# A change to a kernel

A Trainium2 kernel in raw Bass. Each change is traced through the code before it is run; then its result is given, and at the end why.

## The inputs

From the reference program:

~~~python
D_MODEL = 1024
BATCH = 1
SEQ = 256
DEPTH = 2
GRID_W = 64
CTX_LEN = 256
N_HEADS = 16
N_KV_HEADS = 4
HEAD_DIM = 64
GROUP = N_HEADS // N_KV_HEADS
ROPE_THETA = 10000.0
Q_BLOCK = 128
CONV_WIDTH = 3
SC_WIDTH = D_MODEL
DN_HEADS = 8
DN_DIM = 128
DN_CHUNK = 64
D_FF = 2816
N_BRANCH = 3
N_SUB = 3
EPS = 1e-6
ATT_Q = N_HEADS * HEAD_DIM
ATT_KV = N_KV_HEADS * HEAD_DIM
DN_W = DN_HEADS * DN_DIM
BRANCH_W = ATT_Q
SPLIT_SIZES = (ATT_Q, ATT_KV, ATT_KV, SC_WIDTH, SC_WIDTH, SC_WIDTH, 3 * DN_W, DN_W, DN_HEADS, DN_HEADS, DN_HEADS, DN_HEADS, N_BRANCH * D_MODEL)
D_IN_PROJ = ATT_Q + 2 * ATT_KV + 3 * SC_WIDTH + 4 * DN_W + 4 * DN_HEADS + N_BRANCH * D_MODEL
kernel_name = 'hybrid_dit_gqa_shortconv_gdn_macaron'
_drawn_inputs = setup_inputs
def setup_inputs(seed: int = 0) -> dict:
    key = jax.random.key(seed)
    ks = jax.random.split(key, 24)
    f32 = jnp.float32
    D = D_MODEL
    def nrm(k, shape, scale):
        return jax.random.normal(k, shape, f32) * scale
    dt = jnp.exp(jax.random.uniform(ks[17], (DEPTH, 2, DN_HEADS), f32, math.log(1e-3), math.log(1e-1)))
    return {
        'x': nrm(ks[0], (BATCH, SEQ, D), 1.0),
        'c': nrm(ks[1], (BATCH, D), 1.0),
        'ctx': nrm(ks[2], (BATCH, CTX_LEN, D), 1.0),
        'c_ctx': nrm(ks[3], (D,), 1.0),
        'w_ada': nrm(ks[4], (DEPTH, D, 3 * N_SUB * D), 0.5 * D ** -0.5),
        'b_ada': nrm(ks[5], (DEPTH, 3 * N_SUB * D), 0.02),
        'norm_g': 1.0 + nrm(ks[6], (DEPTH, N_SUB, D), 0.05),
        'ffn_w1': nrm(ks[7], (DEPTH, 2, D, D_FF), D ** -0.5),
        'ffn_w3': nrm(ks[8], (DEPTH, 2, D, D_FF), D ** -0.5),
        'ffn_w2': nrm(ks[9], (DEPTH, 2, D_FF, D), D_FF ** -0.5),
        'w_in': nrm(ks[10], (DEPTH, D, D_IN_PROJ), D ** -0.5),
        'b_in': nrm(ks[11], (DEPTH, D_IN_PROJ), 0.02),
        'q_norm_g': 1.0 + nrm(ks[12], (DEPTH, HEAD_DIM), 0.05),
        'k_norm_g': 1.0 + nrm(ks[13], (DEPTH, HEAD_DIM), 0.05),
        'sc_conv': nrm(ks[14], (DEPTH, CONV_WIDTH, SC_WIDTH), CONV_WIDTH ** -0.5),
        'dn_conv': nrm(ks[15], (DEPTH, CONV_WIDTH, 3 * DN_W), CONV_WIDTH ** -0.5),
        'dn_a_log': jnp.log(jax.random.uniform(ks[16], (DEPTH, 2, DN_HEADS), f32, 1.0, 16.0)),
        'dn_dt_bias': dt + jnp.log(-jnp.expm1(-dt)),
        'dn_norm_g': 1.0 + nrm(ks[18], (DEPTH, DN_DIM), 0.05),
        'w_br': nrm(ks[19], (DEPTH, N_BRANCH, BRANCH_W, D), BRANCH_W ** -0.5),
        'w_out': nrm(ks[20], (DEPTH, D, D), D ** -0.5),
        'final_norm_g': 1.0 + nrm(ks[21], (D,), 0.05),
    }
def setup_inputs(seed=0):
    import zlib
    import numpy as np
    out = dict(_drawn_inputs(seed))
    spreads = {}
    factors = {'ctx': 2.742, 'b_in': 4.514, 'q_norm_g': 8.0, 'k_norm_g': 8.0, 'dn_norm_g': 7.252}
    for name, (base, spread) in spreads.items():
        noise = np.random.default_rng([zlib.crc32(name.encode()), seed]).standard_normal(out[name].shape)
        drawn = base * np.exp(spread * noise) if base else spread * noise
        out[name] = __import__('jax').numpy.asarray(drawn.astype(out[name].dtype))
    for name, factor in factors.items():
        out[name] = (out[name] * factor).astype(out[name].dtype)
    return out
~~~

## The kernel

This version passes the check below. Parts that the changes do not touch are left out, as marked.

~~~python
from contextlib import ExitStack, contextmanager
import numpy as np
import concourse.bass as bass
from concourse import mybir
D = 1024
KT = D // 128
SEQ, CTX = 256, 256
T = CTX + SEQ
TC = T // 128
DEPTH = 2
HD = 64
NH, NKV = 16, 4
DNH = 8
# ... lines 14 to 21 left out
ODN, OG, OAB, OGZ = 4608, 7680, 8704, 8736
D_IN = 11808
V_KV = 0
V_Q = 4
V_QG, V_KG = 12, 13
V_HEAD = 14
HV = 13
V_CONV = V_HEAD + DNH * HV
CV = 6
V_GZ = V_CONV + KT * CV
V_NG = V_GZ + 24
V_DNG = V_NG + 24
V_ADA = V_DNG + 1
NVL = V_ADA + 72
V_FG = 2 * NVL
V_C = V_FG + KT
NV = V_C + 2 * KT
C_ID, C_OFF, C_ONE, C_SEL = 0, 128, 256, 384
# ... lines 40 to 53 left out
def plan():
    at, blk = {}, 0
    def take(key, nblocks):
        nonlocal blk
        at[key] = (blk, blk)
        blk += nblocks
    groups, steps = LEADS, []
    def ride(key, n):
        nonlocal groups
        at[key] = (groups, n)
        for i in range(n):
            steps.append((groups + i, blk + i, i == 0 and key[-1] == 0))
        groups += n
    for l in range(DEPTH):
        for f in range(2):
            for p, tiles in enumerate(PIECES):
                n = tiles // 2
                ride(("rides", l, f, p), n if (f == 0 or (l == 0 and p == 0)) else 0)
                take(("up", l, f, p), n)
                take(("down", l, f, p), 2)
            if f == 0:
# ... lines 75 to 85 stand in the diff
    at["blocks"] = blk
# ... lines 87 to 92 stand in the diff
                free = (max(b + 1, 1), 2 + k)
            else:
                free = (b + 2, 2 * k)
    at["ada_loads"] = loads
    return at
def build(nc, stream, h_in, vecs_in, rows_in, wab_in, consts_in, gcd, out):
    f32, f32r = mybir.dt.float32, mybir.dt.float32r
    ALU, ACT, AX = mybir.AluOpType, mybir.ActivationFunctionType, mybir.AxisListType
    ds = bass.ds
    P = plan()
    NB = P["blocks"]
    ctx = ExitStack()
    with ctx:
# ... lines 106 to 113 left out
        uh = sb("uh", [128, KT, T], f32r)
        ul = sb("ul", [128, KT, T], f32r)
        bh = sb("bh", [128, KT, T], f32r)
        bl = sb("bl", [128, KT, T], f32r)
        m = sb("m", [128, KT * T])
        cst = sb("cst", [128, NC])
        vec = sb("vec", [128, NV])
# ... lines 121 to 125 left out
        adaw = sb("ada_raw", [128, 2, 1024])
# ... lines 127 to 140 left out
        bank = [ctx.enter_context(nc.psum_tensor(f"bank{i}", [128, 512], f32)) for i in range(8)]
        wab = m[:, 0:KT * 32]
        m3 = m[:, :].rearrange("p (k t) -> p k t", k=KT)
        ident = cst[:, C_ID:C_ID + 128]
# ... lines 145 to 177 left out
        AT = m[:, 2048:3072].rearrange("p (d t) -> p d t", d=2)
        IT = m[:, 3072:4096].rearrange("p (d t) -> p d t", d=2)
# ... lines 180 to 185 stand in the diff
        asq, ars = s_(4096, 512), s_(4608, 512)
        asw, ax = s_(5120, 512), s_(5632, 512)
# ... lines 188 to 196 left out
        hi_ready, lo_ready, panel_done = sem("hi_ready"), sem("lo_ready"), sem("panel_done")
        pair_done = [sem("pair_done0"), sem("pair_done1")]
# ... lines 199 to 216 left out
        E = {n: sem(n) for n in (
            "hv_ready", "hb_ready", "hgc_ready", "pre_ready", "tap_ready", "conv_ready", "silu_ready", "hsq_ready",
            "l2_sum", "l2_var", "l2_rstd", "kn_ready", "qn_ready", "k_turned", "v_turned", "ktok_ready", "vtok_ready",
            "gram", "kq_sum", "kq_ready", "gs_ready", "dm_ready", "dt_ready", "eg_ready", "qt_ready", "it_ready",
            "at_ready", "atr_ready", "a_turned", "l_ready", "pm_ready", "q_sum", "qi_sum", "qtr_ready",
            "x_ready", "xt_ready", "lx_sum", "sm_ready", "xf_sum", "xf_ready",
# ... lines 223 to 225 left out
        A = {n: sem(n) for n in (
            "a_x", "a_sq", "a_sum", "a_var", "a_rstd", "a_norm", "a_swap", "a_done", "a_vx", "a_vturn", "a_vtok",
            "s_sum", "s_max", "s_exp", "s_scaled", "s_turned", "s_pt", "s_pv", "att_hi", "att_low")}
        C = {n: sem(n) for n in ("c_vec", "c_p4", "c_out", "c_hi", "c_ready", "br_gate", "mh_ready", "mx_ready")}
        out_ready, out_stored = sem("out_ready"), sem("out_stored")
        block = ctx.enter_context(nc.Block())
        class Steps:
# ... lines 233 to 240 left out
            def loop(self, start, stop, per):
                base, self.k = self.base + self.k, 0
                with self.eng.Fori(start, stop) as i:
                    self.base = base + (i - start) * per
                    yield i
                    assert self.k == per, (self.k, per)
                self.base, self.k = base + (stop - start) * per, 0
# ... lines 248 to 250 left out
        def have(eng, s, n):
            eng.wait_ge(s, n + 1)
# ... lines 253 to 260 left out
        def lead(l, j):
            if j == 1:
                return P[("ada1", l, 0)][0]
            g0, rides = P[("rides", l, j // 2, 0)]
# ... lines 265 to 371 left out
        def _(act):
            steps = Steps(act, act_step)
            def split(B, j):
                if isinstance(B, int) and B >= NB:
                    return
                act.wait_ge(raw_in[j], 16 * (B + 1))
                if not (isinstance(B, int) and B == 0):
                    act.wait_ge(panel_done, 4 * (B - 1) + j + 1)
                act.activation(whi[:, j, :], raw[:, j, :], ACT.Copy).then_inc(hi_ready, 1)
# ... lines 381 to 463 left out
                    def step(i, first):
                        B, G, n0 = B0 + i, G0 + i, tile0 + 2 * i
                        if rides and first:
                            ada_evac(g0)
                        for k in range(2):
                            split(B + 1, 2 * k)
                            if rides and k and not first:
                                ada_evac(g0 + i)
                            act.wait_ge(panel_done, 4 * B + 2 * k + 1)
                            have(act, pair_done[k], G)
                            act.activation(sil[:, k, c0:T], bank[2 * k][:, c0:T], ACT.Silu).then_inc(sil_ready, 1)
                            split(B + 1, 2 * k + 1)
                            have(act, pair_done[k], G + 1)
                            act.activation(bh[:, ds(2 * i + k, 1), c0:T].rearrange("p a t -> p (a t)"), hbuf[:, k, c0:T],
                                           ACT.Copy).then_inc(hid_hi, 1)
# ... lines 479 to 557 left out
            def output_and_front(l, b, output, front):
                c0 = CTX if l == DEPTH - 1 else 0
                o, f = l * DNH + b - 1, l * DNH + b
                def low_a(d):
                    act.wait_ge(E["at_ready"], 2 * f + d + 1)
                    act.activation(ATr[:, d, :], AT[:, d, :], ACT.Copy).then_inc(E["atr_ready"], 1)
# ... lines 564 to 583 left out
            def head(l, b, follow):
# ... lines 585 to 588 left out
                for v in range(7):
                    for d in range(2):
# ... lines 591 to 600 left out
                        if follow and at == 2:
                            prep_in(l, b, 1)
                        if follow and at == 3:
                            load_rows(l, b)
# ... lines 605 to 613 stand in the diff
                            split(B + 1, 0)
                        if follow and at == 9:
                            prep_in(l, b, 2)
                            prep_tap(l, b, 2)
                        if follow and at == 10:
                            prep_silu(l, b, 1)
                        if at == 11:
                            split(B + 1, 1)
                        if at == 12:
# ... lines 623 to 628 stand in the diff
                    prep_rsqrt(l, b, 1)
                    decays(l, b)
                    gate_in(l, b)
                output_and_front(l, b, True, follow)
            def heads(l):
                B0 = P[("head", l)][0]
# ... lines 635 to 640 left out
                act.sem_inc(pair_done[0], 1)
# ... lines 642 to 662 left out
                split(B0 + 1, 2)
                with steps.loop(1, DNH - 1, 3) as b:
# ... lines 665 to 696 stand in the diff
            def norm_k(l, k):
                wait(act, A["a_done"], 10 * l + k)
                qk_norm(10 * l + k, kT[:, k, :], 0)
            def qk_norm(na, x, c0):
                act.wait_ge(A["a_x"], na + 1)
                act.activation(asq[:, c0:T], x[:, c0:T], ACT.Square).then_inc(A["a_sq"], 1)
# ... lines 703 to 722 stand in the diff
                na = 10 * l + 2
                log_exp()
                for j in range(8):
                    B = P[("q", l)][0] + j // 4
                    act.wait_ge(panel_done, 4 * B + j % 4 + 1)
                    act.wait_ge(A["a_norm"], na + j - 1)
                    bias_in(j % 4, L + V_Q + j, axs[j % 2], c0)
                    act.wait_ge(A["a_x"], na + j + 1)
# ... lines 731 to 735 left out
                pairs, n0 = att_pairs(l), att_pairs_before(l)
                N = len(pairs)
                def evac_pt(n):
                    for a in range(2):
                        act.wait_ge(A["s_turned"], 2 * (n0 + n) + a + 1)
                        act.activation(PT[:, a, :], bank[6 + a][:, :], ACT.Copy).then_inc(A["s_pt"], 1)
                def out_high(n):
                    if last_of(pairs, n):
                        j = pairs[n][0]
                        act.wait_ge(A["s_pv"], n0 + n + 1)
                        act.activation(bh[:, j, c0:T], bank[j % 2][:, c0:T], ACT.Copy).then_inc(A["att_hi"], 1)
                for n, (j, kind) in enumerate(pairs):
                    for a in range(2):
                        act.wait_ge(A["s_max"], 2 * (n0 + n) + a + 1)
                        if n >= 2:
                            act.wait_ge(A["s_turned"], 2 * (n0 + n - 2) + a + 1)
# ... lines 752 to 764 left out
            def conv(l):
                B0, G0 = P[("conv", l)]
                c0 = CTX if l == DEPTH - 1 else 0
                with steps.loop(0, 2, 0) as i:
                    B = B0 + 3 * i
                    n0 = 8 * l + 4 * i
                    for t in range(4):
                        q = 3 * t
                        split(B + q // 4 + 1, q % 4)
                        act.wait_ge(panel_done, 4 * B + q + 1)
                        act.wait_ge(C["c_vec"], 2 * l + i + 1)
                        have(act, C["c_out"], n0 + t)
                        act.activation(c4[:, c0:T], bank[q % 4][:, c0:T], ACT.Identity,
                                       bias=cvec[:, t * CV:t * CV + 1]).then_inc(C["c_p4"], 1)
# ... lines 779 to 781 left out
                        act.activation(bh[:, ds(4 * i + t, 1), c0:T].rearrange("p a t -> p (a t)"), cz[:, t % 2, c0:T],
                                       ACT.Copy).then_inc(C["c_hi"], 1)
            def project_out(l):
                B0, G0 = P[("out", l)]
                c0 = CTX if l == DEPTH - 1 else 0
                act.wait_ge(panel_done, 4 * B0 - 1)
                have(act, pair_done[1], G0 - 1)
                for t in range(KT):
                    if t >= KT - 2:
                        have(act, pair_done[t % 2], G0)
                    act.activation(uh[:, t, c0:T], m3[:, t, c0:T], ACT.Copy).then_inc(C["mh_ready"], 1)
# ... lines 793 to 800 left out
            for l in range(DEPTH):
# ... lines 802 to 807 left out
                ffn(l, 0)
# ... lines 809 to 815 stand in the diff
                conv(l)
                branch(l, 2)
# ... lines 818 to 823 left out
        def _(dve):
            steps = Steps(dve, dve_step)
            stt = dve.scalar_tensor_tensor
            def split(B, j):
                if isinstance(B, int) and B >= NB:
                    return
                dve.wait_ge(hi_ready, 4 * B + j + 1)
                dve.tensor_tensor(wlo[:, j, :], raw[:, j, :], whi[:, j, :].bitcast(f32), ALU.subtract).then_inc(lo_ready, 1)
            for s in (*pair_done, mod_ready, E["head_ready"], C["c_out"]):
                dve.sem_inc(s, 1)
            dve.memset(cstat[:, :, :], 0.0).then_inc(setup_dve, 1)
            def ada_mod(g, l, local):
                have(dve, ada_turned, g + 1)
                b0 = l * NVL + V_ADA + 4 * local
                bias = vec[:, ds(b0, 4)].rearrange("p (a b) -> p a b", b=1).broadcast_to([128, 4, 2])
# ... lines 839 to 844 left out
            def gates(l, j):
# ... lines 846 to 934 left out
                    def step(i, first):
                        B, G, n0 = B0 + i, G0 + i, tile0 + 2 * i
                        for k in range(2):
                            split(B + 1, 2 * k)
                            if rides and first and k == 0:
                                ada_mod(g0 + i, g0 // ADA_GROUPS, (g0 % ADA_GROUPS) + i)
                            dve.wait_ge(sil_ready, n0 + k + 1)
                            dve.wait_ge(panel_done, 4 * B + 2 * k + 2)
                            dve.tensor_tensor(hbuf[:, k, c0:T], sil[:, k, c0:T], bank[2 * k + 1][:, c0:T],
                                              ALU.mult).then_inc(pair_done[k], 1)
                            split(B + 1, 2 * k + 1)
                            dve.wait_ge(hid_hi, n0 + k + 1)
                            dve.tensor_tensor(bl[:, ds(2 * i + k, 1), c0:T].rearrange("p a t -> p (a t)"), hbuf[:, k, c0:T],
                                              bh[:, ds(2 * i + k, 1), c0:T].rearrange("p a t -> p (a t)").bitcast(f32),
                                              ALU.subtract).then_inc(hid_ready, 1)
                        if rides and not first:
                            ada_mod(g0 + i, g0 // ADA_GROUPS, (g0 % ADA_GROUPS) + i)
# ... lines 952 to 1067 left out
            def output_and_front(l, b, output, front):
# ... lines 1069 to 1077 left out
                def first_level(d):
                    dve.wait_ge(E["a_turned"], 2 * f + d + 1)
# ... lines 1080 to 1084 left out
                if front:
                    if output:
                        dve.wait_ge(E["vn_ready"], 8 * o + 8)
                    dve.tensor_copy(hb[:, :], tab[:, ds(b, 1), :].rearrange("p a n -> p (a n)")).then_inc(E["hb_ready"], 1)
# ... lines 1089 to 1093 left out
                if front:
                    dve.wait_ge(E["gram"], f + 1)
                    dve.tensor_tensor(c4d(Gs), c4d(bank[4][:, :]), bc(cst[:, C_OFF:C_OFF + 128], TC, 128), ALU.mult).then_inc(E["gs_ready"], 1)
# ... lines 1097 to 1100 left out
                    if output:
                        split(P[("head", l)][0] + b + 1, 2)
                    first_level(0)
                if output:
                    dve.wait_ge(E["on_rstd"], o + 1)
                    stt(out=eo[:, 0, c0:T], in0=bank[6][:, c0:T], scalar=vec[:, l * NVL + V_DNG:l * NVL + V_DNG + 1],
# ... lines 1107 to 1114 stand in the diff
            def head(l, b, follow):
                B = P[("head", l)][0] + b
                o = l * DNH + b - 1
                if follow:
# ... lines 1119 to 1137 left out
                for d in range(2):
                    dve.wait_ge(E["q_sum"], 14 * o + 12 + d + 1)
                    dve.tensor_tensor(c4d(XT[:, d, :]), bc(ident, TC, 128), c4d(bank[4 + d][:, :]), ALU.subtract).then_inc(E["xt_ready"], 1)
                    if d == 0:
                        split(B + 1, 1)
                if follow:
                    decay(l, b, 1)
                for d in range(2):
                    dve.wait_ge(E["lx_sum"], 2 * o + d + 1)
# ... lines 1147 to 1152 stand in the diff
                dve.wait_ge(E["it_ready"], 2 * o + 2)
                for s in range(TC):
# ... lines 1155 to 1170 left out
                    if s < TC - 1:
                        for d in range(2):
                            c = chunk(d, s)
                            dve.wait_ge(E["ds_sum"], 6 * o + 2 * s + d + 1)
                            if s == 0:
                                dve.tensor_copy(St[:, 0, d, :], state_bank(d, follow)).then_inc(E["s_ready"], 1)
                            else:
# ... lines 1178 to 1183 stand in the diff
                B0 = P[("head", l)][0]
                if l == 0:
# ... lines 1186 to 1204 left out
                split(B0 + 1, 2)
                with steps.loop(1, DNH - 1, HSTEPS) as b:
# ... lines 1207 to 1213 stand in the diff
                dve.tensor_tensor(ul[:, t, c0:T], m3[:, t, c0:T], uh[:, t, c0:T].bitcast(f32), ALU.subtract).then_inc(C["mx_ready"], 1)
            def branch(l, r):
# ... lines 1216 to 1239 stand in the diff
                            steps.do(dve.tensor_tensor(hbuf[:, k, c0:T], sil[:, k, c0:T], bank[2 * k + 1][:, c0:T], ALU.mult))
                            steps.sync()
                            dve.tensor_tensor(mt, mt, hbuf[:, k, c0:T], ALU.add).then_inc(pair_done[k], 1)
                        split(B + 1, 2 * k + 1)
                    if rides:
# ... lines 1245 to 1260 stand in the diff
                if panel is not None:
                    split(*panel)
                dve.wait_ge(A["a_rstd"], na + 1)
                stt(out=dst[:, c0:T], in0=x[:, c0:T], scalar=vec[:, gcol:gcol + 1], in1=ars[:, c0:T],
                    op0=ALU.mult, op1=ALU.mult).then_inc(A["a_norm"], 1)
                dve.wait_ge(A["a_swap"], na + 1)
                steps.do(dve.tensor_tensor(asw[:, 0:256], bank[5][:, 0:256], cst[:, C_SIN:C_SIN + 256], ALU.mult))
                steps.do(dve.tensor_tensor(asw[:, 256:512], dst[:, CTX:T], cst[:, C_COS:C_COS + 256], ALU.mult))
                steps.sync()
                dve.tensor_tensor(dst[:, CTX:T], asw[:, 0:256], asw[:, 256:512], ALU.add).then_inc(A["a_done"], 1)
            def attention(l):
                c0 = CTX if l == DEPTH - 1 else 0
                L = l * NVL
# ... lines 1274 to 1277 left out
                pairs, n0 = att_pairs(l), att_pairs_before(l)
                N = len(pairs)
                def out_low(n):
                    if last_of(pairs, n):
# ... lines 1282 to 1285 left out
                        if j == 6:
                            dve.wait_ge(A["att_low"], 8 * l + 7)
                            dve.sem_inc(pair_done[0], 2)
                for n, (j, kind) in enumerate(pairs):
                    w = 1 if kind else 2
                    for a in range(2):
                        st = 16 * (n % 2) + 8 * a
                        dve.wait_ge(A["s_sum"], 2 * (n0 + n) + a + 1)
# ... lines 1294 to 1297 left out
                    for a in range(2):
                        st = 16 * (n % 2) + 8 * a
                        dve.wait_ge(A["s_exp"], 2 * (n0 + n) + a + 1)
# ... lines 1301 to 1312 left out
            def conv(l):
# ... lines 1314 to 1320 left out
                with steps.loop(0, 2, 4 * 4 - 2) as i:
                    B = B0 + 3 * i
                    n0 = 8 * l + 4 * i
# ... lines 1324 to 1400 left out
        def _(pe):
            mm = pe.matmul
            def panel(B, j, xh, xl, c0, kts=KT, ready=None, lo=0, hi=None):
                hi = 3 * kts if hi is None else hi
                if lo == 0:
                    pe.wait_ge(lo_ready, 4 * B + j + 1)
                w = lambda t, a: a[:, j, 128 * t:128 * t + 128]
                for n in range(lo, hi):
                    t, r = n // 3, n % 3
                    if ready is not None and r == 0:
                        pe.wait_ge(ready[0], ready[1] + t + 1)
                    a, x = ((whi, xh), (whi, xl), (wlo, xh))[r]
                    last = mm(bank[j][:, c0:T], w(t, a), x[:, t, c0:T], start=n == 0, stop=n == 3 * kts - 1)
                if hi == 3 * kts:
                    last.then_inc(panel_done, 1)
# ... lines 1416 to 1479 left out
            def ffn(l, f, n):
                c0 = CTX if l == DEPTH - 1 and f == 1 else 0
                tile0 = (2 * l + f) * FT
                for p, tiles in enumerate(PIECES):
                    B0, G0 = P[("up", l, f, p)]
                    g0, rides = P[("rides", l, f, p)]
                    def step(i, first):
                        B, G = B0 + i, G0 + i
                        if first and n == 0:
                            first_panels(B, G, (0,) * 4, 0, OPENING)
                            ada_pair(g0, 0)
                            first_panels(B, G, (0,) * 4, 0, FIRST[1] + FIRST[2])
                            ada_pair(g0, 1)
                            first_panels(B, G, (0,) * 4, 0, FIRST[3])
                            ada_turn(g0)
                            return
                        if first:
                            for order in FIRST:
                                first_panels(B, G, (c0,) * 4, n, order)
                            if rides:
                                ada_turn(g0 + i)
                            return
                        for j in range(4):
                            pair_free(G, j)
                            panel(B, j, uh, ul, c0)
                            if rides and j % 2 == 0:
                                ada_pair(g0 + i, j // 2)
                        if rides:
                            ada_turn(g0 + i)
# ... lines 1509 to 1549 left out
            def projections(l, b, issued, follow):
                B0, G0 = P[("head", l)]
                c0 = CTX if l == DEPTH - 1 else 0
# ... lines 1553 to 1566 stand in the diff
                return project
            def output_and_front(l, b, output, front, project):
                B0, G0 = P[("head", l)]
                c0 = CTX if l == DEPTH - 1 else 0
                cs = [c for c in range(TC) if 128 * c >= c0]
# ... lines 1572 to 1592 left out
                pe.wait_ge(E["qn_ready"], f + 1)
# ... lines 1594 to 1598 left out
                for d in range(2):
# ... lines 1600 to 1606 left out
                    last.then_inc(E["a_turned"], 1)
# ... lines 1608 to 1610 left out
            def head(l, b, follow):
                c0 = CTX if l == DEPTH - 1 else 0
                project = projections(l, b, 48, follow)
# ... lines 1614 to 1653 left out
                project(3)
                for d in range(2):
                    pe.wait_ge(E["x_ready"], 2 * o + d + 1)
                    pe.wait_ge(E["sm_ready"], 2 * o + d + 1)
                    for c in range(TC):
# ... lines 1659 to 1664 stand in the diff
                        for d in range(2):
# ... lines 1666 to 1672 stand in the diff
                            pe.wait_ge(E["xf_ready"], 2 * o + d + 1)
                            r = vtok[:, sl(c)]
                        else:
# ... lines 1676 to 1682 stand in the diff
                            pe.wait_ge(E["vd_ready"], 6 * o + 2 * s + d + 1)
                            if not follow and d == 1:
                                pe.wait_ge(E["vn_ready"], 8 * o + 2 * s + d + 1)
                            mm(state_bank(d, follow), ktok[:, sl(c)], vd[:, d, :], start=True, stop=True).then_inc(E["ds_sum"], 1)
                    for d in range(2):
# ... lines 1688 to 1696 left out
                            first[0] = False
# ... lines 1698 to 1707 stand in the diff
                mm(bank[at + n][:, a:T], ones, hsq[:, n, a:T], start=True, stop=True).then_inc(E["l2_sum"], 1)
            def heads(l, n):
                B0, G0 = P[("head", l)]
# ... lines 1711 to 1729 left out
                pe.transpose(bank[7][0:64, 256:384], SM[:, 896:960], ident).then_inc(gct_turned, 1)
                panel(B0, 3, uh, ul, c0s[3], lo=12)
                have(pe, mod_ready, g + 1)
                project = projections(l, 0, 96, True)
# ... lines 1734 to 1737 left out
                output_and_front(l, 0, False, True, project)
                with pe.Fori(1, DNH - 1) as b:
                    head(l, b, True)
                head(l, DNH - 1, True)
                head(l, DNH, False)
# ... lines 1743 to 1749 stand in the diff
                if rides:
                    for i in range(4):
                        for j in range(4):
                            if (i, j) == (0, 1):
                                for s, n in ready:
                                    have(pe, s, n)
                            if (i, j) != (0, 0):
                                pair_free(G0 + i, j)
                                panel(B0 + i, j, *((uh, ul) if j % 2 == 0 else (bh, bl)), c0)
                            if j % 2 == 0:
                                ada_pair(g0 + i, j // 2)
                        ada_turn(g0 + i)
                    return
# ... lines 1763 to 1770 stand in the diff
                        else:
                            qk_swap(10 * l + j // 2, kT[:, j // 2, :])
                else:
                    for j in range(4):
                        if j == 1:
                            for s, n in ready:
                                have(pe, s, n)
# ... lines 1778 to 1784 stand in the diff
            def qk_sum(na, c0):
# ... lines 1786 to 1790 left out
            def v_turn(l):
# ... lines 1792 to 1798 stand in the diff
                pe.wait_ge(A["a_vtok"], 2 * l + 2)
                na = 10 * l + 2
                B0, G0 = P[("q", l)]
                for j in range(10):
                    B, at = B0 + j // 4, j % 4
                    if j < 8:
                        if j < 4:
                            pair_free(G0, at)
                        else:
                            pe.wait_ge(A["a_x"], na + j - 3)
# ... lines 1809 to 1818 left out
                pairs, n0 = att_pairs(l), att_pairs_before(l)
                N = len(pairs)
                def scores(n):
                    j, kind = pairs[n]
                    q, p = q_tile(j), j // 4
                    if n >= 2:
                        pe.wait_ge(A["s_exp"], 2 * (n0 + n - 1))
# ... lines 1826 to 1834 left out
                def turn(n):
                    for a in range(2):
                        pe.wait_ge(A["s_scaled"], 2 * (n0 + n) + a + 1)
# ... lines 1838 to 1877 left out
            pe.sem_inc(ada_turned, 1)
# ... lines 1879 to 1886 left out
                ada_turn(g)
# ... lines 1888 to 1894 stand in the diff
                branch(l, 2, [(pair_done[1], P[("conv", l)][1] + 6)])
                project_out(l)
                ffn(l, 1, 3 * l + 2)
def _tables():
    c = np.zeros((128, NC), np.float32)
# ... lines 1900 to 1930 left out
def _panels(w):
    k, mm = w.shape
    p = w.reshape(k // 128, 128, mm // 128, 128).transpose(2, 1, 0, 3)
    if k < 1024:
        p = np.concatenate([p, np.zeros((p.shape[0], 128, 8 - k // 128, 128), np.float32)], 2)
    return p.reshape(-1, 128, 1024)
def _stream(w_ada, ffn_w1, ffn_w3, ffn_w2, w_in, w_br, w_out):
    P = plan()
    s = np.zeros((4 * P["blocks"] + 4 * DEPTH * ADA_GROUPS, 128, 1024), np.float32)
    def put(key, panels):
        b = P[key][0]
        s[4 * b:4 * b + len(panels)] = panels
# ... lines 1943 to 1947 left out
        at = 4 * (P["blocks"] + g)
        s[at:at + 4] = ada(g)
    qo = _q_order()
    for l in range(DEPTH):
        wi = w_in[l]
        for f in range(2):
# ... lines 1954 to 1964 left out
            if f == 0:
                parts = [_panels(wi[:, o:o + 1024]) for o in (ODN, ODN + 1024, ODN + 2048, OG)]
                put(("head", l), np.stack(parts, 1).reshape(-1, 128, 1024))
                for r, br in enumerate((2, 0, 1)):
# ... lines 1969 to 1976 stand in the diff
                put(("conv", l), np.stack(parts, 1).reshape(-1, 128, 1024))
                put(("out", l), _panels(w_out[l]))
    return s
def _fm(v):
    return v.reshape(-1, 128).T
def _vectors(c, c_ctx, b_ada, norm_g, b_in, q_norm_g, k_norm_g, sc_conv, dn_conv, dn_norm_g, final_norm_g):
    v = np.zeros((128, NV), np.float32)
    for l in range(DEPTH):
        L, b = l * NVL, b_in[l]
        def put(at, x):
            v[:, L + at:L + at + x.shape[1]] = x
# ... lines 1988 to 2002 left out
        for r, br in enumerate((2, 0, 1)):
# ... lines 2004 to 2038 left out
~~~

## The check

Each version is built for the chip and then run in the instruction-level simulator with its race detector on. The run must end, and the outputs must be finite and agree with the reference within bounds. A version can fail by a data race, a semaphore race, a deadlock, NaN or inf, wrong values, a read of memory that it has not written, or a refusal by the build. The simulator fills memory that was never written with NaN and refuses most reads of bytes that still belong to an earlier tile.

## Change 1, to the kernel above

~~~diff
--- before.py
+++ after.py
@@ -75,11 +75,12 @@
                 ride(("ada1", l, 0), 1)
                 take(("head", l), DNH)
                 take(("kv", l), 1)
-                take(("br", l, 0), 4)
+                take(("gates", l), 1)
+                take(("br", l, 0), 3)
                 take(("q", l), 2)
-                ride(("rides", l, "br"), 4 if l == 0 else 0)
                 take(("br", l, 1), 4)
                 take(("conv", l), 6)
+                ride(("rides", l, "br"), 4 if l == 0 else 0)
                 take(("br", l, 2), 4)
                 take(("out", l), 2)
     assert groups == DEPTH * ADA_GROUPS
@@ -87,6 +88,8 @@
     loads = {}
     free = (0, 3)
     for g, b, lead in steps:
+        if g == at[("rides", 0, "br")][0]:
+            free = (at[("br", 0, 1)][0], 0)
         for k in range(2):
             loads.setdefault(free, []).append(2 * g + k)
             if lead:
@@ -180,6 +183,8 @@
         eg = gcr
         ATr, XT, Pm = (scr_r[:, k, :].rearrange("p (d t) -> p d t", d=2) for k in range(3))
         X = ATr
+        vraw = AT
+        kept = adaw[:, :, :].rearrange("p s (a t) -> p (s a) t", a=2)
         kT = s_(0, 1024).rearrange("p (a t) -> p a t", a=2)
         vt = s_(1024, 1024).rearrange("p (a c f) -> p a c f", a=2, c=TC)
         qx = s_(2048, 2048).rearrange("p (a t) -> p a t", a=4)
@@ -605,9 +610,13 @@
                             prep_tap(l, b, 1)
                         if at == 4:
                             split(B, 3)
+                        if not follow and at in (1, 2):
+                            key_in(l, at - 1)
                         if at == 6:
                             have(act, E["head_ready"], o)
                             act.activation(gate[:, c0:T], gpre[:, c0:T], ACT.Silu)
+                        if not follow and at == 10:
+                            value_in(l, 0)
                         if follow and at == 7:
                             prep_silu(l, b, 0)
                         if at == 8:
@@ -623,6 +632,9 @@
                             split(B + 1, 2)
                 if follow:
                     prep_silu(l, b, 2)
+                else:
+                    value_in(l, 1)
+                    split(B + 1, 3)
                 log_exp()
                 if follow:
                     prep_rsqrt(l, b, 0)
@@ -665,32 +677,57 @@
                     head(l, b, True)
                 head(l, DNH - 1, True)
                 head(l, DNH, False)
-                split(B0 + DNH + 1, 3)
+            def key_in(l, j):
+                act.wait_ge(E["qn_ready"], DNH * (l + 1))
+                act.wait_ge(panel_done, 4 * P[("kv", l)][0] + j + 1)
+                bias_in(j, l * NVL + V_KV + j, kT[:, j, :], 0)
+                if j:
+                    act.wait_ge(A["a_x"], 10 * l + 2)
+                    act.sem_inc(pair_done[0], 1)
+            def value_in(l, j):
+                act.wait_ge(E["a_turned"], 2 * DNH * (l + 1))
+                act.wait_ge(panel_done, 4 * P[("kv", l)][0] + j + 3)
+                act.activation(vraw[:, j, :], bank[2 + j][:, :], ACT.Identity,
+                               bias=vec[:, l * NVL + V_KV + 2 + j:l * NVL + V_KV + 3 + j]).then_inc(A["a_vx"], 1)
+                if j:
+                    act.wait_ge(A["a_vx"], 2 * l + 2)
+                    act.sem_inc(pair_done[1], 1)
+            def first_gates(l):
+                B, _ = P[("gates", l)]
+                c0 = CTX if l == DEPTH - 1 else 0
+                for t in range(4):
+                    act.wait_ge(panel_done, 4 * B + t + 1)
+                    act.activation(kept[:, t, c0:T], bank[t][:, c0:T], ACT.Sigmoid,
+                                   bias=vec[:, l * NVL + V_GZ + t:l * NVL + V_GZ + t + 1]).then_inc(C["br_gate"], 1)
+                    if t % 2:
+                        act.wait_ge(C["br_gate"], 24 * l + t + 1)
+                        act.sem_inc(pair_done[t // 2], 1)
+                    split(B + 1, t)
             def branch(l, r):
                 B0, G0 = P[("br", l, r)]
                 c0 = CTX if l == DEPTH - 1 else 0
-                n0 = (3 * l + r) * 8
-                g0, rides = P[("rides", l, "br")] if r == 1 else (0, 0)
+                g0, rides = P[("rides", l, "br")] if r == 2 else (0, 0)
                 def step(i):
                     B = B0 + i
                     for k in range(2):
-                        if r == 0 and isinstance(i, int):
-                            norm_k(l, k)
                         split(B + 1, 2 * k)
                         if rides and k:
                             ada_evac(g0 + i)
                         act.wait_ge(panel_done, 4 * B + 2 * k + 1)
                         have(act, pair_done[k], G0 + i)
                         act.activation(sil[:, k, c0:T], bank[2 * k][:, c0:T], ACT.Sigmoid,
-                                       bias=vec[:, ds(l * NVL + V_GZ + 8 * r + 2 * i + k, 1)]).then_inc(C["br_gate"], 1)
+                                       bias=vec[:, ds(l * NVL + V_GZ + 8 * r + 2 * i + k + (2 if r == 0 else 0), 1)]).then_inc(C["br_gate"], 1)
                         split(B + 1, 2 * k + 1)
                 if rides:
                     for i in range(4):
                         step(i)
                     return
                 if r == 0:
-                    step(0)
-                with act.Fori(1 if r == 0 else 0, 4) as i:
+                    for k in range(2):
+                        norm_k(l, k)
+                        split(B0 + 1, 2 * k)
+                        split(B0 + 1, 2 * k + 1)
+                with act.Fori(1 if r == 0 else 0, 3 if r == 0 else 4) as i:
                     step(i)
             def bias_in(j, bcol, dst, c0):
                 act.activation(dst[:, c0:T], bank[j][:, c0:T], ACT.Identity, bias=vec[:, bcol:bcol + 1]).then_inc(A["a_x"], 1)
@@ -703,20 +740,6 @@
                 log_exp()
                 act.wait_ge(A["a_var"], na + 1)
                 rsqrt(ars[:, c0:T], ars[:, c0:T], A["a_rstd"])
-            def attention_kv(l):
-                B0, _ = P[("kv", l)]
-                L = l * NVL
-                have(act, E["head_ready"], DNH * (l + 1))
-                act.wait_ge(panel_done, 4 * B0 + 4)
-                for j in range(2):
-                    bias_in(j, L + V_KV + j, kT[:, j, :], 0)
-                act.wait_ge(A["a_x"], 10 * l + 2)
-                act.sem_inc(pair_done[0], 1)
-                for j in range(2):
-                    act.activation(qx[:, j, :], bank[2 + j][:, :], ACT.Identity,
-                                   bias=vec[:, L + V_KV + 2 + j:L + V_KV + 3 + j]).then_inc(A["a_vx"], 1)
-                act.wait_ge(A["a_vx"], 2 * l + 2)
-                act.sem_inc(pair_done[1], 1)
             def attention(l):
                 c0 = CTX if l == DEPTH - 1 else 0
                 L = l * NVL
@@ -809,7 +832,7 @@
                 norm_rstd(3 * l + 1)
                 norm(3 * l + 1, l, 1)
                 heads(l)
-                attention_kv(l)
+                first_gates(l)
                 branch(l, 0)
                 attention(l)
                 branch(l, 1)
@@ -1107,8 +1130,6 @@
                         in1=eo[:, 1, c0:T], op0=ALU.mult, op1=ALU.mult).then_inc(E["eo_ready"], 1)
                 if front:
                     first_level(1)
-                elif output:
-                    split(P[("head", l)][0] + b + 1, 2)
                 if output:
                     dve.wait_ge(E["eo_ready"], o + 1)
                     dve.tensor_tensor(gate[:, c0:T], gate[:, c0:T], eo[:, 0, c0:T], ALU.mult).then_inc(E["on_ready"], 1)
@@ -1147,6 +1168,8 @@
                     dve.tensor_tensor(c4d(Pm[:, d, :]), c4d(bank[4 + d][:, :]), bc(ident, TC, 128), ALU.subtract).then_inc(E["sm_ready"], 1)
                 if follow:
                     prep_var(l, b)
+                else:
+                    split(B + 1, 2)
                 for d in range(2):
                     dve.wait_ge(E["xf_sum"], 2 * o + d + 1)
                     dve.tensor_tensor(XTf[:, d, :], XT[:, d, :].bitcast(f32), bank[7 - d][:, :], ALU.subtract).then_inc(E["xf_ready"], 1)
@@ -1178,6 +1201,8 @@
                                 dve.wait_ge(E["s_ready"], 6 * o + 2 * (s - 1) + d + 1)
                                 stt(out=St[:, s % 2, d, :], in0=St[:, (s - 1) % 2, d, :], scalar=hb[:, hcol(HB_TOT, d, c)],
                                     in1=state_bank(d, follow), op0=ALU.mult, op1=ALU.add).then_inc(E["s_ready"], 1)
+                if not follow:
+                    split(B + 1, 3)
                 output_and_front(l, b, True, follow)
             HSTEPS = 6 + 3
             def heads(l):
@@ -1207,7 +1232,8 @@
                     head(l, b, True)
                 head(l, DNH - 1, True)
                 head(l, DNH, False)
-                split(B0 + DNH + 1, 3)
+                for t in range(4):
+                    split(P[("gates", l)][0] + 1, t)
             def m_low(l, t):
                 c0 = CTX if l == DEPTH - 1 else 0
                 dve.wait_ge(C["mh_ready"], 8 * l + t + 1)
@@ -1216,24 +1242,18 @@
                 B0, G0 = P[("br", l, r)]
                 c0 = CTX if l == DEPTH - 1 else 0
                 n0 = (3 * l + r) * 8
-                g0, rides = P[("rides", l, "br")] if r == 1 else (0, 0)
+                g0, rides = P[("rides", l, "br")] if r == 2 else (0, 0)
                 def step(i, last=False):
                     B = B0 + i
                     for k in range(2):
-                        if r == 0 and isinstance(i, int):
-                            if k == 0:
-                                for j in range(2):
-                                    dve.wait_ge(A["a_vturn"], 2 * l + j + 1)
-                                    dve.tensor_copy(vt[:, j, :, :].rearrange("p c f -> p (c f)"),
-                                                    bank[6 + j][:, :]).then_inc(A["a_vtok"], 1)
-                            qk_norm(10 * l + k, l * NVL + V_KG, kT[:, k, :], kT[:, k, :], 0)
                         split(B + 1, 2 * k)
                         if last and k:
                             for t in range(KT - 1):
                                 m_low(l, t)
                         dve.wait_ge(panel_done, 4 * B + 2 * k + 2)
-                        dve.wait_ge(C["br_gate"], n0 + 2 * i + k + 1)
-                        mt = m3[:, ds(2 * i + k, 1), c0:T].rearrange("p a t -> p (a t)")
+                        t0 = 2 * i + k + (2 if r == 0 else 0)
+                        dve.wait_ge(C["br_gate"], n0 + t0 + 1)
+                        mt = m3[:, ds(t0, 1), c0:T].rearrange("p a t -> p (a t)")
                         if r == 0:
                             dve.tensor_tensor(mt, sil[:, k, c0:T], bank[2 * k + 1][:, c0:T], ALU.mult).then_inc(pair_done[k], 1)
                         else:
@@ -1245,16 +1265,28 @@
                         ada_mod(g0 + i, (g0 + i) // ADA_GROUPS, (g0 + i) % ADA_GROUPS)
                 if rides:
                     for i in range(4):
-                        step(i)
+                        step(i, i == 3)
                 else:
                     if r == 0:
-                        step(0)
-                    with steps.loop(1 if r == 0 else 0, 3 if r == 2 else 4, 0 if r == 0 else 2) as i:
+                        for j in range(2):
+                            dve.wait_ge(A["a_vturn"], 2 * l + j + 1)
+                            dve.tensor_copy(vt[:, j, :, :].rearrange("p c f -> p (c f)"),
+                                            bank[6 + j][:, :]).then_inc(A["a_vtok"], 1)
+                        for t in range(4):
+                            if t % 2 == 0:
+                                qk_norm(10 * l + t // 2, l * NVL + V_KG, kT[:, t // 2, :], kT[:, t // 2, :], 0)
+                            split(B0 + 1, t)
+                            dve.wait_ge(panel_done, 4 * B0 + t + 1)
+                            dve.wait_ge(C["br_gate"], n0 + t + 1)
+                            last = dve.tensor_tensor(m3[:, t, c0:T], kept[:, t, c0:T], bank[t][:, c0:T], ALU.mult)
+                            if t % 2:
+                                last.then_inc(pair_done[t // 2], 1)
+                    with steps.loop(1 if r == 0 else 0, 4 if r == 1 else 3, 0 if r == 0 else 2) as i:
                         step(i)
                     if r == 2:
                         step(3, True)
                 for k in range(2):
-                    have(dve, pair_done[k], G0 + 4)
+                    have(dve, pair_done[k], G0 + (3 if r == 0 else 4))
             def qk_norm(na, gcol, x, dst, c0, panel=None):
                 dve.wait_ge(A["a_sum"], na + 1)
                 dve.tensor_scalar(ars[:, c0:T], bank[4][:, c0:T], 1.0 / HD, EPS, ALU.mult, ALU.add).then_inc(A["a_var"], 1)
@@ -1553,14 +1585,14 @@
                 B, G = B0 + b, G0 + b
                 at_ = [issued]
                 def project(n):
-                    n = n if follow else min(n, 96 - at_[0])
+                    n = n if follow else min(n, 192 - at_[0])
                     while n:
                         k_, at = at_[0] // 24, at_[0] % 24
                         k = min(n, 24 - at)
                         j, nxt = k_ % 4, k_ // 4
                         if at == 0:
                             pair_free(G + nxt, j)
-                        all_tokens = j in (1, 2) or (not follow if nxt == 0 else isinstance(b, int) and b == DNH - 1)
+                        all_tokens = nxt == 0 if not follow else j in (1, 2) or (nxt == 1 and isinstance(b, int) and b == DNH - 1)
                         panel(B + nxt, j, uh, ul, 0 if all_tokens else c0, lo=at, hi=at + k)
                         at_[0] += k
                         n -= k
@@ -1659,6 +1691,7 @@
                         last = mm(bank[7 - d][:, sl(c)], X[:, d, sl(c)], Pm[:, d, sl(c)], start=True, stop=True)
                     last.then_inc(E["xf_sum"], 1)
                 project(3)
+                more = (lambda n: n) if follow else (lambda n: {1: 3, 2: 4, 3: 8}[n] * (2 if c0 else 1))
                 first = [True]
                 for s in range(TC):
                     if s:
@@ -1666,7 +1699,7 @@
                             c = chunk(d, s)
                             pe.wait_ge(E["s_ready"], 6 * o + 2 * (s - 1) + d + 1)
                             mm(bank[4 + d][:, 0:128], qkv[:, 1, sl(c)], St[:, (s - 1) % 2, d, :], start=True, stop=True).then_inc(E["ks_sum"], 1)
-                        project(1)
+                        project(more(1))
                     for d in range(2):
                         c = chunk(d, s)
                         if s == 0:
@@ -1676,7 +1709,7 @@
                             pe.wait_ge(E["r_ready"], 6 * o + 2 * (s - 1) + d + 1)
                             r = Rr[:, d, :]
                         mm(bank[4 + d][:, 128:256], XTf[:, d, sl(c)], r, start=True, stop=True).then_inc(E["y_sum"], 1)
-                    project(2)
+                    project(more(2))
                     for d in range(2):
                         c = chunk(d, s)
                         if s < TC - 1:
@@ -1698,10 +1731,12 @@
                         last = mm(bank[6][:, sl(c)], vn[:, d, :], IT[:, d, sl(c)], start=first[0],
                                   stop=False, skip_group_check=True)
                         first[0] = False
-                    project(1)
+                    project(more(1) if s < TC - 1 else 1)
                 last.then_inc(E["o_sum"], 1)
-                project(3)
+                project(more(3))
                 output_and_front(l, b, True, follow, project)
+                if not follow:
+                    project(192)
             def square_sum(l, b, n, at=0):
                 a = (CTX if l == DEPTH - 1 else 0) if n else 0
                 pe.wait_ge(E["hsq_ready"], 2 * (l * DNH + b) + n + 1)
@@ -1743,7 +1778,7 @@
             def branch(l, r, ready):
                 B0, G0 = P[("br", l, r)]
                 c0 = CTX if l == DEPTH - 1 else 0
-                g0, rides = P[("rides", l, "br")] if r == 1 else (0, 0)
+                g0, rides = P[("rides", l, "br")] if r == 2 else (0, 0)
                 if r == 0:
                     for s, n in ready:
                         have(pe, s, n)
@@ -1763,8 +1798,9 @@
                 if r == 0:
                     for j in range(4):
                         pair_free(G0, j)
-                        panel(B0, j, *((uh, ul) if j % 2 == 0 else (bh, bl)), c0)
+                        panel(B0, j, bh, bl, c0)
                         if j == 0:
+                            pe.wait_ge(E["eo_ready"], DNH * (l + 1))
                             v_turn(l)
                         if j % 2 == 0:
                             qk_sum(10 * l + j // 2, 0)
@@ -1778,7 +1814,7 @@
                         if (r, j) != (1, 0):
                             pair_free(G0, j)
                             panel(B0, j, *((uh, ul) if j % 2 == 0 else (bh, bl)), c0)
-                with pe.Fori(1, 4) as i:
+                with pe.Fori(1, 3 if r == 0 else 4) as i:
                     for j in range(4):
                         pair_free(G0 + i, j)
                         panel(B0 + i, j, *((uh, ul) if j % 2 == 0 else (bh, bl)), c0)
@@ -1792,7 +1828,7 @@
                 for j in range(2):
                     pe.wait_ge(A["a_vx"], 2 * l + j + 1)
                     for c in range(TC):
-                        last = pe.transpose(bank[6 + j][:, 128 * c:128 * c + 128], qx[:, j, 128 * c:128 * c + 128], ident)
+                        last = pe.transpose(bank[6 + j][:, 128 * c:128 * c + 128], vraw[:, j, 128 * c:128 * c + 128], ident)
                     last.then_inc(A["a_vturn"], 1)
             def attention(l):
                 c0 = CTX if l == DEPTH - 1 else 0
@@ -1888,7 +1924,7 @@
             for l in range(DEPTH):
                 ffn(l, 0, 3 * l)
                 heads(l, 3 * l + 1)
-                branch(l, 0, [(pair_done[1], P[("kv", l)][1] + 1)])
+                branch(l, 0, [(E["head_ready"], DNH * (l + 1))])
                 attention(l)
                 branch(l, 1, [(A["att_low"], 8 * l + 7)])
                 conv(l)
@@ -1969,8 +2005,12 @@
                     wb = w_br[l, br]
                     if br == 0:
                         wb = wb[qo]
-                    pr = np.stack([_panels(wi[:, OGZ + 1024 * br:OGZ + 1024 * br + 1024]), _panels(wb)], 1)
-                    put(("br", l, r), pr.reshape(-1, 128, 1024))
+                    gz, pr = _panels(wi[:, OGZ + 1024 * br:OGZ + 1024 * br + 1024]), _panels(wb)
+                    if r == 0:
+                        put(("gates", l), gz[0:4])
+                        put(("br", l, r), np.concatenate([pr[0:4], np.stack([gz[4:8], pr[4:8]], 1).reshape(-1, 128, 1024)]))
+                    else:
+                        put(("br", l, r), np.stack([gz, pr], 1).reshape(-1, 128, 1024))
                 put(("kv", l), _panels(wi[:, OK:OK + 512]))
                 put(("q", l), _panels(wi[:, OQ:OQ + 1024][:, qo]))
                 parts = [_panels(wi[:, o:o + 1024]) for o in (O4, O5, O3)]
~~~

### Trace

1. Hunks in order.
 - plan(): `("gates", l)` takes one block, `br 0` shrinks 4→3, and `("rides", l, "br")` moves from before `br 1` to before `br 2`.
 - loads: `free` is reset to (first block of `br(0,1)`, 0) for the first br ride.
 - Aliases: `vraw = AT` (m 2048:3072); `kept` = the `adaw` bytes seen as 4 tiles of 512.
 - ACT head: `key_in`, `value_in` and a split enter the last head.
 - ACT after heads: `first_gates` replaces `attention_kv`; `branch` rides on r == 2, and r == 0 runs three blocks.
 - DVE: splits move; `branch` rides on r == 2, and r == 0 multiplies `kept` by banks 0..3.
 - PE: `project` reaches 192 (kv and gates); `more` paces it; `branch` rides on r == 2; r == 0's first block is four (bh, bl) panels; `v_turn` reads `vraw`.
 - Main loop: branch 0's ready becomes `head_ready`. Stream packing follows the plan.

2. Block numbering. Before: head 8, kv 1, br0 4, q 2. After: head 8, kv 1, gates 1, br0 3, q 2. The total is unchanged, so later blocks keep their numbers. The stream puts gz[0:4] in gates, pr[0:4] in br0's first block, and pairs (gz, pr) 4..7 in the other two. ACT, DVE and PE loop i = 1, 2 with t0 = 2i+k+2 = 4..7. Consistent.

3. Does the last head project the right panels? `project` starts at 48 of 192: k_ = 2, 3 are kv panels 2, 3 (nxt 0, all tokens); k_ = 4..7 are gates panels 0..3 (nxt 1, c0). The closing `project(192)` is capped by `min(n, 192 - at_[0])`. The gates panels need `lo_ready` from DVE's `split(B + 1, 0..3)`; the last two sit after `prep_var`'s place and after the s loop, and the latter precedes DVE's `output_and_front`. PE's work for the s loop is issued before any closing project call, so no cycle shows. Gates panels 2 and 3 need pair_done[1] for kv, which `value_in(l, 1)` gives after its own wait on kv panel 3. This closes on the printed lines.

4. Is `vraw` overwritten or written too early? `value_in` waits on `a_turned` for both directions of all heads; ACT's own `ATr` copy from AT is in `low_a`. The m tiles 4, 5 over the same columns are written by DVE at t0 = 4, 5, after `dve.wait_ge(A["a_vturn"], 2 * l + j + 1)`, which follows PE's transposes. Ordered. kT's bytes at `s_(0, 1024)` are in a scratch buffer whose other users are left out; nothing can be said there.

5. Is `kept` hit by an ada DMA? At l = 0 the first br load is now attached to block br1, panel 0. A raw slot for (br1, 0) presumably waits for the split of q's second block, which DVE issues after `have(dve, pair_done[k], G0 + (3 if r == 0 else 4))`, and so after the `kept` reads. The DMA queue's code is left out, but the placement agrees. At l = 1 no ride remains after `ada1`: br is given 0, and f == 1 gets 0. No clash is shown.

6. The moved rides: does PE's ride path in `branch` suit r == 2? After the change, at l = 0, r = 2 gives rides = 4, and PE runs:
 `if (i, j) != (0, 0): pair_free(G0 + i, j); panel(B0 + i, j, ...)`.
 So panel (B0, 0) is skipped in this path. It was written for r == 1. The other path says `if (r, j) != (1, 0):` before its panel, so only branch 1's first panel is issued elsewhere; for r = 2 that path issues panel 0 itself. Before the change branch 2 took that path at both layers, and it still does at l = 1. So the conv part that precedes it does not issue (br2, 0), or `panel_done` would be one too high there. Neither the guard nor a call around it is changed by the diff. Panel (br2 block 0, 0) of layer 0 is therefore never issued.
 For r = 1 at l = 0 the plain path now runs and skips (1, 0), which is right.

7. What follows? Let B be br2's first block. Before it `panel_done` is 4B. PE issues panels 1, 2, 3, so the counts are 4B+1, 4B+2, 4B+3.
 - ACT k = 0: `split(B + 1, 0)` and the wait on 4B+1 are met by panel 1; the Sigmoid reads bank 0 with conv's old contents, finite but wrong.
 - DVE k = 0 waits on 4B+2, met by panel 2, and multiplies `sil` by bank 1 into `hbuf`; pair_done[0] rises.
 - ACT `split(B + 1, 3)` waits on 4B+4, and DVE k = 1 waits on 4B+4. The count is 4B+3 until PE issues (B+1, 0). That panel needs `lo_ready` for (B+1, 0), made after ACT's first split, and pair_done[0], already raised. It runs, and the count reaches 4B+4.
 So every wait is met one panel later than intended, and the branch still moves. A later wait is stricter, so the shift itself opens no race.

8. Middle trip, i = 1: DVE k = 1 needs 4(B+1)+4; PE must complete (B+2, 0), whose own waits are for pair_done[0] of step 1 and its split. It moves again. i = 2 is alike.

9. Last trip, i = 3, block b3 = B+3, with the out block at b3+1. PE has issued 15 of 16 panels, so the count stops at 4·b3+3.
 - ACT in `step(3)`, k = 1: `split(B + 1, 3)` waits `panel_done >= 4*b3 + 4`. It blocks.
 - DVE: with last and k = 1 it runs `m_low(t)` for t = 0..6, waiting on `mh_ready`, which ACT gives in `project_out`, after the blocked split. It blocks too.
 - PE: its ada pairs and turn do not use `panel_done`; the next increment could come only from (out, 0). That panel's stationary split is done, but its input `uh` is the mixed tensor that ACT writes with `mh_ready` and DVE follows with `mx_ready`. Tile 7 of m comes from DVE's k = 1 product, which waits `panel_done >= 4*b3 + 4`.
 PE's `project_out` lines are left out, but `panel`'s `ready` argument and `mx_ready` exist for such a wait. The circle is closed: PE waits on DVE, DVE on ACT, ACT on PE.

10. Could DMA or another engine supply the missing count? `panel_done` is raised in `last.then_inc(panel_done, 1)` in PE's `panel`; no other printed line does so.

11. Remaining places, briefly. Ride loads during br2: the fourth step's second load is attached to (out+1, 0), which waits on the split of (out, 0), made in br2's step 3 and met. DVE's `step(i, i == 3)` restores the `m_low` calls on the ride path. Bank reads in `first_gates` follow their own `panel_done` waits, and `kept` is written before DVE's `br_gate` wait.

12. Weighing. The stale read of bank 0 gives finite wrong values in layer 0, but the run cannot reach a comparison: the missing panel leaves `panel_done` one short, and ACT, DVE and PE stop at the end of branch 2 on every schedule. Unseen scratch aliasing in the last head could race earlier, but no printed line shows it. The forecast is a hang in layer 0.

Verdict before the run: it deadlocks (chance of passing: 3 in 100).

### Result

The version deadlocked.

~~~text
DeadlockException: Deadlock detected!
simulate(): machine quiescent with 48 timeline(s) still parked — deadlock:
  core 0 I-1491: parked on SemWait { wait: SyncWait { sync_type: semaphore, id: 143, ant_name: Some("sq_ready"), wait_mode: sem_ge_imm, wait_value: Some(18), wait_reg: None }, receive_overhead_ns: 8 }
  core 0 I-16941: parked on SemWait { wait: SyncWait { sync_type: semaphore, id: 253, ant_name: Some("mx_ready"), wait_mode: sem_ge_imm, wait_value: Some(1), wait_reg: None }, receive_overhead_ns: 29 }
~~~

## Trying a fix

Step 6 found it, and steps 9 and 10 its end: the guard `(i, j) != (0, 0)` drops branch 2's first panel. The parked wait on `mx_ready` for 1 fits step 9's PE wait for layer 0. Only two of 48 parked timelines are shown; `sq_ready` 18 is likely downstream.

~~~diff
--- before.py
+++ after.py
@@ -1789,7 +1789,6 @@
                                 for s, n in ready:
                                     have(pe, s, n)
-                            if (i, j) != (0, 0):
-                                pair_free(G0 + i, j)
-                                panel(B0 + i, j, *((uh, ul) if j % 2 == 0 else (bh, bl)), c0)
+                            pair_free(G0 + i, j)
+                            panel(B0 + i, j, *((uh, ul) if j % 2 == 0 else (bh, bl)), c0)
                             if j % 2 == 0:
                                 ada_pair(g0 + i, j // 2)
~~~

The ride path now issues all sixteen panels, so `panel_done` reaches 4·b3+4 and `project_out` can start. Panel 0 reads `uh` and `ul`, as in the plain path, and the wait for conv's output still precedes panel 1. What remains unproved is behind the hang: layer 1, where `more` doubles the pacing and could reach gates panel 3 before DVE's last split, and the values themselves. Layer 0 ran through the same heads, so a pass is likely. Chance of passing: 82 in 100.

The patched version passed the check.

The pass confirms that the skipped panel was the fault: the patch supplies it and adds no waits beyond that panel's own, the one in `pair_free` and the `lo_ready` wait inside `panel`. That cures the fault, gives up nothing of the change, and leaves the rides on branch 2. No other printed guard needs mending. The `sq_ready` reading and the forecast's worry over the pacing of `more` rested on left-out lines; the pass, in the simulator and not on a chip, bears out the pacing there.

## Why change 1 failed

Every count waited for needs its increment; the rule comes from the code's own waits. Before the change rides meant r == 1, so the ride path's skip agreed with the plain path's `(r, j) != (1, 0)`, and branch 2 took the plain path, which issued its first panel.

On a chip (not run) the same waits could not be met; the Trainium skill's page on debugging hangs names an unsatisfiable set of semaphore waits as a cause of hangs.

The trace in hindsight. Step 6 decided it, and step 9 holds with it; 15 of 16 panels and 4·b3+3 recount correctly.

Step 3 says it "closes on the printed lines", yet the earlier `project` calls of the last head are left out, so its pacing rested on unseen code. Step 5's "presumably" about the raw slot, step 9's PE wait and step 11's ride loads also rested on left-out lines; the message fits the PE wait.

The stale read of bank 0 is gone from the patched version, which issues that panel. Its pass settles, in the simulator only, the doubts about scratch aliasing and `kept`.

To carry over. When work that rides on one call of a shared routine is moved to another call, check every special case in the riding path, such as a skipped first panel, against the call it was written for, and recount the increments up to the last wait.
